# A change to a kernel

A Trainium2 kernel in raw Bass. Each change is traced through the code before it is run; then its result is given, and at the end why.

## The inputs

From the reference program:

~~~python
D_MODEL = 1024
BATCH = 1
SEQ = 256
DEPTH = 2
EPS = 1e-6
MIX_W = 512
N_BRANCH = 4
A_HEADS = 4
A_V_DIM = MIX_W // A_HEADS
A_QK_DIM = A_V_DIM // 2
ATTN_Q_BLOCK = 128
B_HEADS = 4
B_HEAD_DIM = MIX_W // B_HEADS
MOBA_BLOCK = 256
MOBA_TOPK = 3
MOBA_Q_CHUNK = 16
C_WIDTH = MIX_W
C_GROUPS = 8
C_GROUP_DIM = C_WIDTH // C_GROUPS
C_CONV = 4
LRU_C = 8.0
D_HEADS = 4
D_HEAD_DIM = MIX_W // D_HEADS
D_CONV = 4
DELTA_CHUNK = 64
IN_SIZES = (MIX_W, MIX_W, MIX_W,
            MIX_W, MIX_W, MIX_W,
            C_WIDTH, C_WIDTH,
            MIX_W, MIX_W, MIX_W, MIX_W,
            D_HEADS, D_HEADS)
IN_COLS = sum(IN_SIZES)
FFN_DENSE = 2816
N_EXPERTS = 8
TOP_K = 2
FFN_EXPERT = 3584
N_DENSE = (DEPTH + 1) // 2
N_MOE = DEPTH // 2
kernel_name = "hybrid_gated_parallel_mixers_moe"
~~~

The reference program's inputs, by name, type and shape:

~~~text
x: float32 [1, 256, 1024]
norm_mix: float32 [2, 1024]
norm_ffn: float32 [2, 1024]
norm_final: float32 [1024]
w_in: float32 [2, 1024, 6152]
lam_q1: float32 [2, 64]
lam_k1: float32 [2, 64]
lam_q2: float32 [2, 64]
lam_k2: float32 [2, 64]
a_subln: float32 [2, 128]
c_conv_w: float32 [2, 4, 512]
c_conv_b: float32 [2, 512]
c_w_a: float32 [2, 8, 64, 64]
c_b_a: float32 [2, 8, 64]
c_w_x: float32 [2, 8, 64, 64]
c_b_x: float32 [2, 8, 64]
c_lambda: float32 [2, 512]
d_conv_w: float32 [2, 4, 1536]
d_A_log: float32 [2, 4]
d_dt_bias: float32 [2, 4]
d_norm: float32 [2, 128]
w_gate: float32 [2, 1024, 4, 1024]
b_gate: float32 [2, 4, 1024]
w_branch: float32 [2, 4, 512, 1024]
w_out: float32 [2, 1024, 1024]
ffn_w1: float32 [1, 1024, 2816]
ffn_w3: float32 [1, 1024, 2816]
ffn_w2: float32 [1, 2816, 1024]
router: float32 [1, 1024, 8]
moe_w1: float32 [1, 8, 1024, 3584]
moe_w3: float32 [1, 8, 1024, 3584]
moe_w2: float32 [1, 8, 3584, 1024]
~~~

## The kernel

This version passes the check below. Parts that the changes do not touch are left out, as marked.

~~~python
import math
from contextlib import ExitStack
import concourse.bass as bass
from concourse import mybir
F32 = mybir.dt.float32
F32R = mybir.dt.float32r
I32 = mybir.dt.int32
ALU = mybir.AluOpType
ACT = mybir.ActivationFunctionType
AX = mybir.AxisListType.X
P = 128
LAYERS, SEQ, DM = 2, 256, 1024
TT = SEQ // P
KD = DM // P
MIX = 512
# ... lines 16 to 19 left out
UC = 256
UNIT = KD * UC
MIX_SLOTS, FFN_SLOTS = 2, 6
NEG = -1.0e30
LRU_C = 8.0
EXPERTS, TOP_K = 8, 2
FFN, FFE = 2816, 3584
CHUNK = UC
DENSE_CHUNKS, MOE_CHUNKS = FFN // CHUNK, FFE // CHUNK
OVERFLOWS = (TOP_K * SEQ) // (P + 1)
PASSES = EXPERTS + OVERFLOWS
# ... lines 31 to 36 left out
C_IDENT, C_ONES, C_TRI, C_TRIX, C_CAUSAL, C_NEGT = 0, 128, 256, 384, 512, 768
# ... lines 38 to 41 left out
C_COLS = C_HALF + 32
# ... lines 43 to 52 left out
class Order:
    def __init__(self, eng, own):
        self.eng, self.own, self.count, self.open = eng, own, {}, []
    def run(self, ins, sem=None):
        sem = self.own if sem is None else sem
        ins.then_inc(sem, 1)
        self.count[sem.name] = self.count.get(sem.name, 0) + 1
        if sem not in self.open:
            self.open.append(sem)
    def settle(self):
        for sem in self.open:
            self.eng.wait_ge(sem, self.count[sem.name])
        self.open = []
    def step(self, ins, sem=None):
        self.run(ins, sem)
        self.settle()
def mixer_schedule():
# ... lines 70 to 94 left out
    for j in range(BRANCHES * 4):
        out.append(("branch", j))
        if j % 4 == 0 and j < 12:
            out.append(("stage", j // 4 + 1))
    out += [("out", j) for j in range(DM // UC)]
    return out
def product3(pe, out, operands, n, hi_ready=None, lo_ready=None, count=0):
    for i, (a, b) in enumerate(((0, 0), (0, 1), (1, 0))):
        for k in range(n):
            if k % (n // 2) == 0 and b == 0 and count:
                pe.wait_ge(lo_ready if a else hi_ready, count + k // (n // 2))
            lhsT, rhs = operands(a, b, k)
            last = pe.matmul(out, lhsT, rhs, start=(i == 0 and k == 0), stop=(i == 2 and k == n - 1))
    return last
def hybrid_trunk(nc, x, consts, params, cdiag, mix_units, dense_units, moe_units, norm_final, out):
    with ExitStack() as ctx:
        def sb(name, shape, dt=F32):
            return ctx.enter_context(nc.sbuf_tensor(name, shape, dt))
# ... lines 113 to 117 left out
        con = sb("con", [P, C_COLS])
        par = sb("par", [P, P_COLS])
        h = sb("h", [P, TT, DM])
        raw = [sb(f"raw{i}", [P, UNIT])[:, :] for i in range(MIX_SLOTS)]
        w_hi = [sb(f"w_hi{i}", [P, UNIT])[:, :].bitcast(F32R) for i in range(2)]
# ... lines 123 to 128 stand in the diff
        work_c = sb("work_c", [P, 6, NB, SEQ])
        work_d = sb("work_d", [P, 12 * (SEQ + 3)])
        work_e = sb("work_e", [P, 3, NB * SEQ])
        dcv = sb("dcv", [P, 12, SEQ])
        zt = sb("zt", [P, TT, MIX])
        dexp = sb("dexp", [P, TT, HEADS, P])
        sm = sb("sm", [P, 2, 2, SEQ])
        wT = sb("wT", [P, 2, SEQ])
        def in_gates(b0, b1):
            return gates[:, b0:b1, :].rearrange("p k t -> p (k t)")
        xs = in_gates(0, 8).rearrange("p (a d) -> p a d", a=TT)
# ... lines 140 to 142 left out
        cpad = in_gates(24, 29)[:, 0:NB * (SEQ + 3)].rearrange("p (b t) -> p b t", b=NB)
        dtmp, dusel = (in_gates(b, b + 4).rearrange("p (t h d) -> p t h d", t=TT, h=HEADS) for b in (24, 28))
        ot = zt[:, :, :].rearrange("p t (h d) -> p t h d", h=HEADS)
        banks_all = ctx.enter_context(nc.psum_tensor("banks_all", [P, 8, 512], F32))
        psum = [banks_all[:, i, :] for i in range(8)]
        ident = con[:, C_IDENT:C_IDENT + P]
# ... lines 149 to 162 left out
        def heads_of(view):
            return view.rearrange("p (t h d) -> p t h d", t=TT, h=HEADS)
# ... lines 165 to 174 left out
        oT = [view.rearrange("p (b t) -> p b t", b=NB) if view is not None else oT_c[:, :, :]
              for view in (work_e[:, 0, :], work_e[:, 1, :], None, work_e[:, 2, :])]
        staged = [(x_hi[:, 0:NB, :], x_lo[:, 0:NB, :]),
                  tuple(v.rearrange("p (b t) -> p b t", b=NB) for v in (st_hi, st_lo))]
        ffn_raw = raw + [work_c[:, 2 * i:2 * i + 2, :, :].rearrange("p a b t -> p (a b t)") for i in range(3)]
        ffn_raw += [dcv[:, 0:8, :].rearrange("p b t -> p (b t)")]
# ... lines 181 to 186 stand in the diff
        xsel = in_gates(16, 20).rearrange("p (k s) -> p k s", k=KD)
        yexp = in_gates(20, 24)
        at = [0]
# ... lines 190 to 203 left out
        def cols2(n):
            at2[0] += n
            return work_d[:, at2[0] - n:at2[0]]
        lg, eq, one1, one2, pick, gsel, member, vslot = (cols2(16) for _ in range(8))
# ... lines 208 to 216 stand in the diff
            sp_arg sp_exp c_conv_ready c_gates_psum c_tanh c_a_t c_coef c_sqrt c_gelu_arg c_gelu_tanh
            ba_psum ba_cols ba_act dg_ready
            d_conv_ready d_tanh_ready d_silu_ready d_tok_psum d_tok_ready d_ss_ready d_rs_ready
            d_unit_ready d_back_psum d_T_ready d_cum_psum d_gcum_ready d_args_ready d_exp_ready d_ub_ready
            d_kk_psum d_u_ready d_xy_init dusel_ready inv_p_psum inv_p_ready inv_x_psum xy_ready
            r0_ready v0_psum v0_ready s_psum s_ready ks_psum ks_taken r1_ready v1_psum v1_ready
            o_psum o_ss_ready o_rs_ready z_tanh d_out_ready d_oT_psum
            at_s_psum at_s_taken at_max_ready at_exp_ready at_w_ready at_t_psum at_t_ready at_o_psum
# ... lines 225 to 230 stand in the diff
        for name in names.split():
            S[name] = sem(name)
        slot_loaded = [sem(f"slot_loaded{i}") for i in range(FFN_SLOTS)]
        def clear_semaphores():
            nums = sorted(s.num for s in sem_list)
            assert nums == list(range(nums[0], nums[-1] + 1))
            with nc.Block() as block:
                @block.sync
                def _(sp):
                    sp.sem_clear(range(nums[0], nums[-1] + 1))
        with nc.Block() as block:
            @block.sync
            def _(sp):
                sp.dma_start(con[:, :], consts).then_inc(S["in_loaded"], 16)
                sp.dma_start(h[:, :, :], x.rearrange("(t p) d -> p t d", p=P)).then_inc(S["in_loaded"], 16)
                sp.wait_ge(S["in_loaded"], 32)
        clear_semaphores()
        def norm_act(act, o):
            for t in range(TT):
                o.run(act.activation(in_gates(8, 12), h[:, t, :], ACT.Square,
                                     scale=DM ** -0.5, accum_out=ss[:, t:t + 1]), S["sumsq_ready"])
# ... lines 252 to 279 left out
        def norm_split_act(act, o):
            for t in range(TT):
                for q in range(2):
                    act.wait_ge(S["xraw_ready"], 2 * t + q + 1)
                    cut = (slice(None), slice(4 * q, 4 * q + 4), slice(t * P, (t + 1) * P))
                    o.run(act.activation(x_hi[cut], xraw[cut], ACT.Copy), S["x_hi_ready"])
        def norm_split_dve(dve, o):
            for t in range(TT):
                for q in range(2):
                    dve.wait_ge(S["x_hi_ready"], 2 * t + q + 1)
                    dve.wait_ge(S["xraw_ready"], 2 * t + q + 1)
                    cut = (slice(None), slice(4 * q, 4 * q + 4), slice(t * P, (t + 1) * P))
                    o.run(dve.tensor_tensor(x_lo[cut], xraw[cut], x_hi[cut].bitcast(F32), ALU.subtract),
                          S["x_lo_ready"])
        def softplus_dve(dve, o, n, sem_arg, sem_exp, count):
# ... lines 295 to 297 left out
            dve.wait_ge(sem_exp, count)
# ... lines 299 to 313 left out
        def mixer_block(layer):
            with nc.Block() as block:
                @block.sync
                def _(sp):
# ... lines 318 to 321 left out
                    for u in range(MIX_UNITS):
                        if u >= MIX_SLOTS:
                            sp.wait_ge(S["unit_lo"], 2 * (u - MIX_SLOTS) + 2)
                        sp.dma_start(raw[u % MIX_SLOTS],
                                     mix_units[bass.ds(layer, 1), u, :, :].rearrange("l p c -> p (l c)")
                                     ).then_inc(slot_loaded[u % MIX_SLOTS], 16)
                @block.tensor
                def _(pe):
                    def unit(u, k):
                        return [w[u % 2].rearrange("p (k c) -> p k c", k=k) for w in (w_hi, w_lo)]
                    def proj(j):
# ... lines 333 to 339 left out
                        if U_Z <= u < U_A or u in (16, 17, 22, 23):
                            def operands(a, b, k):
                                return x[b][:, k, f * P:(f + 1) * P], w[a][:, k, :]
                        else:
                            def operands(a, b, k):
# ... lines 345 to 563 left out
                def _(act):
# ... lines 565 to 567 left out
                    def split_hi(half):
                        u, f = divmod(half, 2)
                        if u < MIX_UNITS:
                            if u >= 2:
                                act.wait_ge(S["unit_done"], u - 1)
                            act.wait_ge(slot_loaded[u % MIX_SLOTS], 16 * (u // MIX_SLOTS + 1))
                            cut = (slice(None), slice(f * UNIT // 2, (f + 1) * UNIT // 2))
                            copy(w_hi[u % 2][cut], raw[u % MIX_SLOTS][cut], S["unit_hi"])
# ... lines 576 to 587 left out
                    def proj(j):
# ... lines 589 to 614 left out
                        else:
                            for f in range(2):
                                b = 2 * (u - U_GATE) + f
                                ins = act.activation(gates[:, b, :], bank[:, f, :], ACT.Tanh,
# ... lines 619 to 653 left out
                    def d_tok(part):
                        if part == 0:
                            d_tanh(2)
                        for n in ((0, 1, 2, 3), (4, 5))[part]:
# ... lines 658 to 660 left out
                            copy((qtok, ktok, vtok)[g][:, t], hb(psum[3 + n % 5]), S["d_tok_ready"],
                                 scale=0.5 if g == 2 else 1.0)
# ... lines 663 to 774 left out
                def _(dve):
                    o = Order(dve, S["dve_own"])
                    TMPD = dtmp
                    def split_lo(half):
                        u, f = divmod(half, 2)
                        if u < MIX_UNITS:
                            dve.wait_ge(S["unit_hi"], half + 1)
                            cut = (slice(None), slice(f * UNIT // 2, (f + 1) * UNIT // 2))
                            o.run(dve.tensor_tensor(w_lo[u % 2][cut], raw[u % MIX_SLOTS][cut],
                                                    w_hi[u % 2][cut].bitcast(F32),
                                                    ALU.subtract), S["unit_lo"])
# ... lines 786 to 813 left out
                    def conv(dst, src, w, n0, n1, bias, ready):
                        for tap in range(TAPS):
                            for b in range(n0, n1):
                                col = w[:, b * TAPS + tap:b * TAPS + tap + 1]
                                if tap == 0 and bias is None:
                                    ins = dve.tensor_scalar(dst[:, b, :], src[:, b, 0:SEQ], col, None, ALU.mult)
                                elif tap == 0:
                                    ins = dve.tensor_scalar(dst[:, b, :], src[:, b, 0:SEQ], col, bias[:, b:b + 1],
                                                            ALU.mult, ALU.add)
                                else:
                                    ins = dve.scalar_tensor_tensor(dst[:, b, :], src[:, b, tap:tap + SEQ], col,
# ... lines 825 to 976 left out
                    def at_s(i):
# ... lines 978 to 988 left out
                        scale = (64 if b == 0 else P) ** -0.5
# ... lines 990 to 1013 left out
                    def at_oT(b):
# ... lines 1015 to 1026 left out
                        else:
                            o.settle()
                            dve.sem_inc(S["a_out_ready"], 1)
# ... lines 1030 to 1082 left out
        AHEAD = 2
        def over_chunks(eng, n, step):
            with eng.Fori(0, n // 2) as j:
                step(2 * j, 0, j)
                step(2 * j + 1, 1, j)
            if n % 2:
                step(n - 1, 0, n // 2)
        def load_chunk(sp, source, base, base_half):
            def step(c, half, j):
                sp.wait_ge(S["h13_psum"], base + c + 1)
                for i in range(2):
                    sp.dma_start(ffn_raw[3 * half + i], source(3 * c + i)).then_inc(slot_loaded[3 * half + i], 16)
                sp.wait_ge(S["w2_used"], base + c + 1)
                sp.dma_start(ffn_raw[3 * half + 2], source(3 * c + 2)).then_inc(slot_loaded[3 * half + 2], 16)
            return step
        def pe_chunks(pe, n, base, base_half, xT, width, product):
            def up(c, half, j):
                pe.wait_ge(S["f_hT_ready"], base + c + 1)
                for i in range(2):
                    pe.wait_ge(slot_loaded[3 * half + i], (base_half + j + 1) * 16)
                    w = ffn_raw[3 * half + i].rearrange("p (k c) -> p k c", k=KD)
                    for f in range(2):
                        for k in range(KD):
                            last = pe.matmul(psum[2 * half + i][:, f * width:(f + 1) * width],
                                             w[:, k, f * P:(f + 1) * P], xT[:, k, :], start=(k == 0),
                                             stop=(k == KD - 1))
                last.then_inc(S["h13_psum"], 1)
            def down(c, half, j, first=False, final=False):
                pe.wait_ge(S["f_hT_ready"], base + c + AHEAD + 1)
                pe.wait_ge(slot_loaded[3 * half + 2], (base_half + j + 1) * 16)
                w = ffn_raw[3 * half + 2].rearrange("p (f c) -> p f c", f=2)
                for f in range(2):
                    last = product(hT[half][:, f * width:(f + 1) * width], w[:, f, :], first and f == 0,
                                   final and f == 1)
                last.then_inc(S["w2_used"], 1)
            up(0, 0, 0)
            up(1, 1, 0)
            down(0, 0, 0, first=True)
            with pe.Fori(0, (n - 2) // 2) as j:
                up(2 * j + 2, 0, j + 1)
                down(2 * j + 1, 1, j)
                up(2 * j + 3, 1, j + 1)
                down(2 * j + 2, 0, j + 1)
            if n % 2:
                up(n - 1, 0, n // 2)
                down(n - 2, 1, n // 2 - 1)
                down(n - 1, 0, n // 2, final=True)
            else:
                down(n - 1, 1, n // 2 - 1, final=True)
        def act_chunk(act, base, width):
            def step(c, half, j):
                act.wait_ge(S["h13_psum"], base + c + AHEAD + 1)
                act.wait_ge(S["f_hT_ready"], base + c + 1)
                act.activation(fth[half][:, 0:2 * width], psum[2 * half][:, 0:2 * width], ACT.Tanh,
                               scale=0.5).then_inc(S["f_tanh"], 1)
            return step
        def dve_chunk(dve, base, width):
            def step(c, half, j):
                n = 2 * width
                dve.wait_ge(S["f_tanh"], base + c + 1)
                dve.scalar_tensor_tensor(fs[half][:, 0:n], fth[half][:, 0:n], 1.0, psum[2 * half][:, 0:n],
                                         ALU.add, ALU.mult).then_inc(S["f_h_ready"], 1)
                dve.wait_ge(S["w2_used"], base + c + 1)
                dve.wait_ge(S["f_h_ready"], base + c + 1)
                dve.tensor_tensor(hT[half][:, 0:n], fs[half][:, 0:n], psum[2 * half + 1][:, 0:n],
                                  ALU.mult).then_inc(S["f_hT_ready"], 1)
            return step
        def dense_block():
            with nc.Block() as block:
                @block.sync
                def _(sp):
                    over_chunks(sp, DENSE_CHUNKS, load_chunk(
                        sp, lambda u: dense_units[bass.ds(u, 1), :, :].rearrange("l p c -> p (l c)"), 0, 0))
                    sp.wait_ge(S["w2_used"], DENSE_CHUNKS + AHEAD)
                @block.tensor
                def _(pe):
                    pe.sem_inc(S["h13_psum"], AHEAD)
                    pe.sem_inc(S["w2_used"], AHEAD)
                    norm_pe(pe)
                    pe.wait_ge(S["xraw_ready"], 4)
                    def product(lhsT, w, first, final):
                        for t in range(TT):
                            for n in range(2):
                                last = pe.matmul(psum[4 + 2 * t + n][:, :], lhsT[:, t * P:(t + 1) * P],
                                                 w[:, n * 512:(n + 1) * 512], start=first, stop=final)
                        return last
                    pe_chunks(pe, DENSE_CHUNKS, 0, 0, xraw, SEQ, product)
                @block.scalar
                def _(act):
                    norm_act(act, Order(act, S["act_own"]))
                    over_chunks(act, DENSE_CHUNKS, act_chunk(act, 0, SEQ))
# ... lines 1174 to 1177 left out
                def _(dve):
                    o = Order(dve, S["dve_own"])
                    dve.sem_inc(S["f_hT_ready"], AHEAD)
                    norm_dve(dve, o, par_of("norm_ffn"))
                    over_chunks(dve, DENSE_CHUNKS, dve_chunk(dve, 0, SEQ))
                    dve.wait_ge(S["w2_used"], DENSE_CHUNKS + AHEAD)
                    for t in range(TT):
                        for n in range(2):
                            v = h[:, t, n * 512:(n + 1) * 512]
# ... lines 1187 to 1210 stand in the diff
                    for t in range(TT):
                        for k in range(KD):
                            last = pe.matmul(psum[0][:, 8 * t:8 * t + 8], xraw[:, k, t * P:(t + 1) * P], r[:, k, :],
                                             start=(k == 0), stop=(k == KD - 1))
# ... lines 1215 to 1217 left out
                    pe.matmul(psum[1][:, 0:8], trix, m[:, 0, :], start=True, stop=True)
                    pe.matmul(psum[1][:, 8:16], ones, m[:, 0, :], start=True, stop=False)
                    pe.matmul(psum[1][:, 8:16], trix, m[:, 1, :], start=False, stop=True)
# ... lines 1221 to 1284 stand in the diff
                    erev = con[:, C_EREV:C_EREV + EXPERTS]
                    def te(c):
                        return c.rearrange("p (t e) -> p t e", t=TT)
                    def each_t(row):
                        return row.unsqueeze(1).to_broadcast([P, TT, EXPERTS])
                    def each_e(c):
                        return c.unsqueeze(2).to_broadcast([P, TT, EXPERTS])
                    def best(src, value, chosen):
                        o.step(dve.tensor_reduce(value, te(src), AX, ALU.max))
                        o.step(dve.tensor_tensor(te(eq), te(src), each_e(value), ALU.is_equal))
                        o.step(dve.tensor_tensor(te(eq), te(eq), each_t(erev), ALU.mult))
                        o.step(dve.tensor_reduce(fi, te(eq), AX, ALU.max))
                        o.step(dve.tensor_tensor(te(chosen), each_t(erev), each_e(fi), ALU.is_equal))
# ... lines 1298 to 1303 left out
                    o.step(dve.tensor_tensor(dm, m1, m0, ALU.subtract), S["rt_arg"])
# ... lines 1305 to 1314 left out
                    o.step(dve.tensor_scalar(over, psum[1][:, 16:24], float(P), None, ALU.is_gt))
                    o.step(dve.memset(onesE, 1.0))
                    o.step(dve.tensor_tensor_scan(incl, onesE, over, 0.0, ALU.mult, ALU.add))
                    o.step(dve.tensor_tensor(pos, incl, over, ALU.subtract))
                    so = slot_of.rearrange("p (t q) -> p t q", t=TT)
                    go = gate_of.rearrange("p (t q) -> p t q", t=TT)
# ... lines 1321 to 1327 stand in the diff
                        o.step(dve.scalar_tensor_tensor(sq, pos, float(q), over, ALU.is_equal, ALU.mult))
                        o.step(dve.tensor_tensor(tmp8, sq, eidx, ALU.mult))
                        o.step(dve.tensor_reduce(table[:, EXPERTS + q:EXPERTS + q + 1], tmp8, AX, ALU.add))
                        for src, dst, shift in ((vslot, so, -float(P)), (gsel, go, 0.0)):
                            o.step(dve.tensor_tensor(te(pick), te(src), each_t(sq), ALU.mult))
                            o.step(dve.tensor_reduce(fi, te(pick), AX, ALU.add))
# ... lines 1334 to 1366 stand in the diff
            with nc.If(layer < 1):
                dense_block()
            with nc.Else():
                moe_block()
            clear_semaphores()
        with nc.Block() as block:
            gain_row = raw[0][:, 0:DM]
            @block.sync
            def _(sp):
                sp.dma_start(gain_row, norm_final).then_inc(S["in_loaded"], 16)
                for t in range(TT):
                    sp.wait_ge(S["xs_ready"], t + 1)
                    sp.dma_start(out[t * P:(t + 1) * P, :], xs[:, t, :]).then_inc(S["out_stored"], 16)
                sp.wait_ge(S["out_stored"], TT * 16)
# ... lines 1381 to 1477 left out
~~~

## The check

Each version is built for the chip and then run in the instruction-level simulator with its race detector on. The run must end, and the outputs must be finite and agree with the reference within bounds. A version can fail by a data race, a semaphore race, a deadlock, NaN or inf, wrong values, a read of memory that it has not written, or a refusal by the build. The simulator fills memory that was never written with NaN and refuses most reads of bytes that still belong to an earlier tile.

## Change 1, to the kernel above

~~~diff
--- before.py
+++ after.py
@@ -123,6 +123,8 @@
         w_lo = [sb(f"w_lo{i}", [P, UNIT])[:, :].bitcast(F32R) for i in range(2)]
         x_hi, x_lo = (sb(n, [P, KD, SEQ])[:, :, :].bitcast(F32R) for n in ("x_hi", "x_lo"))
         st_hi, st_lo = (sb(n, [P, 4 * SEQ])[:, :].bitcast(F32R) for n in ("st_hi", "st_lo"))
+        ht_hi, ht_lo = ([v[:, i * CHUNK:(i + 1) * CHUNK].bitcast(F32R) for i in range(2)]
+                        for v in (sb("ht_hi", [P, 2 * CHUNK]), sb("ht_lo", [P, 2 * CHUNK])))
         small = sb("small", [P, 512])
         gates = sb("gates", [P, BRANCHES * KD, SEQ])
         oT_c = sb("oT_c", [P, NB, SEQ])
@@ -181,6 +183,10 @@
         hT = [dexp[:, :, :, :].rearrange("p t h d -> p (t h d)")[:, i * 512:(i + 1) * 512] for i in range(2)]
         fth = [in_gates(28, 32)[:, i * 512:(i + 1) * 512] for i in range(2)]
         fs = [in_gates(24, 28)[:, i * 512:(i + 1) * 512] for i in range(2)]
+        hf = [zt[:, i, 0:CHUNK] for i in range(2)]
+        w_parts = [(w_hi[0], w_lo[0]), (w_hi[1], w_lo[1]),
+                   tuple(v.rearrange("p k t -> p (k t)") for v in (x_hi, x_lo))]
+        xsel_hi, xsel_lo = (v.rearrange("p (k s) -> p k s", k=KD) for v in (st_hi, st_lo))
         sel = sm[:, 0, :, 0:P]
         selg = sm[:, 1, :, 0:P]
         selgT = wT[:, 0, :]
@@ -208,9 +214,9 @@
         m0, m1, dm, em, p0, p1, fi = (cols2(2) for _ in range(7))
         cnt, over, pos, incl, tmp8, onesE = (cols2(EXPERTS) for _ in range(6))
         selq = cols2(OVERFLOWS * EXPERTS)
-        slot_of, gate_of = cols2(TT * PASSES), cols2(TT * PASSES)
-        table = cols2(PASSES + 1)
-        table_i = sb("table_i", [P, PASSES + 1], I32)
+        slot_of, gate_of = cols2(TT * (PASSES + 1)), cols2(TT * (PASSES + 1))
+        table = cols2(PASSES + 2)
+        table_i = sb("table_i", [P, PASSES + 2], I32)
         names = """in_loaded small_loaded act_own dve_own pool_own
             sumsq_ready rstd_ready xs_ready xT_psum xraw_ready x_hi_ready x_lo_ready
             unit_hi unit_lo unit_done proj_evac st_hi_ready st_lo_ready acc_hi_ready acc_lo_ready
@@ -225,6 +231,8 @@
             at_o_taken a_ss_ready a_rs_ready a_out_ready at_oT_psum lam_arg lam_exp
             c_out_ready oA_ready oB_ready oD_ready br_psum br_taken acc_ready out_psum
             h13_psum f_tanh f_h_ready f_hT_ready y_psum w13_used w2_used f_out_taken
+            h1_psum h3_psum hT_psum f_s_ready f_hi_ready f_lo_ready
+            w1_hi w1_lo w3_hi w3_lo w2_hi w2_lo xsel_ready xsel_hi_ready xsel_lo_ready
             rt_psum rt_arg rt_exp rt_member rank_psum table_ready
             sel_ready gather_psum gather_ready selT_psum selT_ready y_ready scat_psum scat_taken out_stored"""
         S = {}
@@ -1187,24 +1195,41 @@
                             o.run(dve.scalar_tensor_tensor(v, psum[4 + 2 * t + n][:, :], 0.5, v, ALU.mult, ALU.add))
                     o.settle()
         def moe_block():
-            n_passes = PASSES
+            n = MOE_CHUNKS
+            kinds = ("w1", "w3", "w2")
+            def half_of(view, f):
+                return view[:, f * UNIT // 2:(f + 1) * UNIT // 2]
             with nc.Block() as block:
                 @block.sync
                 def _(sp):
+                    def load(row, i, slot):
+                        sp.dma_start(ffn_raw[2 * i + slot], moe_units[row, :, :].rearrange("l p c -> p (l c)")
+                                     ).then_inc(slot_loaded[2 * i + slot], 16)
+                    def load_chunk_of(expert, c, q, slot):
+                        for i, kind in enumerate(kinds):
+                            sp.wait_ge(S[kind + "_lo"], 2 * q - 2)
+                            load(bass.ds((expert * n + c) * 3 + i, 1), i, slot)
+                    for c in range(2):
+                        for i in range(3):
+                            load(slice(3 * c + i, 3 * c + i + 1), i, c)
                     sp.wait_ge(S["table_ready"], 1)
-                    total = sp.value_load(table_i[0:1, PASSES:PASSES + 1], min_val=EXPERTS, max_val=PASSES)
-                    with sp.Fori(0, n_passes) as p:
+                    total = sp.value_load(table_i[0:1, PASSES + 1:PASSES + 2], min_val=EXPERTS, max_val=PASSES)
+                    with sp.Fori(0, PASSES) as p:
                         expert = sp.value_load(table_i[0:1, bass.ds(p, 1)], min_val=0, max_val=EXPERTS - 1)
+                        after = sp.value_load(table_i[0:1, bass.ds(p + 1, 1)], min_val=0, max_val=EXPERTS - 1)
                         with sp.If(p < total):
-                            over_chunks(sp, MOE_CHUNKS, load_chunk(
-                                sp, lambda u: moe_units[bass.ds(expert * (3 * MOE_CHUNKS) + u, 1), :, :]
-                                .rearrange("l p c -> p (l c)"), p * MOE_CHUNKS, p * (MOE_CHUNKS // 2)))
+                            with sp.Fori(0, (n - 2) // 2) as j:
+                                for k in range(2):
+                                    load_chunk_of(expert, 2 * j + 2 + k, p * n + 2 * j + 2 + k, k)
+                            for k in range(2):
+                                load_chunk_of(after, k, p * n + n + k, k)
                         with sp.Else():
                             sp.nop()
+                    for slot in slot_loaded:
+                        sp.wait_ge(slot, total * (n // 2 * 16) + 16)
                 @block.tensor
                 def _(pe):
-                    pe.sem_inc(S["h13_psum"], AHEAD)
-                    pe.sem_inc(S["w2_used"], AHEAD)
+                    pe.sem_inc(S["w2_used"], 1)
                     norm_pe(pe)
                     pe.wait_ge(S["xraw_ready"], 4)
                     r = par_of("router").rearrange("p (k e) -> p k e", k=KD)
@@ -1221,64 +1246,159 @@
                     pe.matmul(psum[1][:, 16:24], ones, m[:, 0, :], start=True, stop=False)
                     pe.matmul(psum[1][:, 16:24], ones, m[:, 1, :], start=False, stop=True).then_inc(S["rank_psum"], 1)
                     pe.wait_ge(S["table_ready"], 1)
-                    total = pe.value_load(table_i[0:1, PASSES:PASSES + 1], min_val=EXPERTS, max_val=PASSES)
-                    with pe.Fori(0, n_passes) as p:
+                    total = pe.value_load(table_i[0:1, PASSES + 1:PASSES + 2], min_val=EXPERTS, max_val=PASSES)
+                    def gather(p):
+                        for k in range(KD):
+                            for t in range(TT):
+                                last = pe.matmul(psum[6 + k // 4][:, (k % 4) * P:(k % 4 + 1) * P],
+                                                 xs[:, t, k * P:(k + 1) * P], sel[:, t, :], start=(t == 0),
+                                                 stop=(t == TT - 1))
+                        last.then_inc(S["gather_psum"], 1)
+                    def scatter(t, p):
+                        pe.wait_ge(S["y_ready"], p * 2 + 2)
+                        pe.wait_ge(S["selT_ready"], p + 1)
+                        pe.wait_ge(S["scat_taken"], p * 4 + 2 * t + 2)
+                        for m in range(2):
+                            last = pe.matmul(psum[6 + m][:, :], selgT[:, t * P:(t + 1) * P],
+                                             yexp[:, m * 512:(m + 1) * 512], start=True, stop=True)
+                        last.then_inc(S["scat_psum"], 1)
+                    def up(i, par_, q):
+                        w = [v.rearrange("p (k c) -> p k c", k=KD) for v in w_parts[i]]
+                        x = (xsel_hi, xsel_lo)
+                        product3(pe, psum[par_][:, i * CHUNK:(i + 1) * CHUNK],
+                                 lambda a, b, k: (x[b][:, k, :], w[a][:, k, :]), KD,
+                                 S[kinds[i] + "_hi"], S[kinds[i] + "_lo"], q * 2 + 1
+                                 ).then_inc(S[("h1_psum", "h3_psum")[i]], 1)
+                    def turn(par_, q):
+                        pe.wait_ge(S["f_h_ready"], q + 1)
+                        for f in range(2):
+                            last = pe.transpose(psum[2 + par_][:, f * P:(f + 1) * P], hf[par_][:, f * P:(f + 1) * P],
+                                                ident)
+                        last.then_inc(S["hT_psum"], 1)
+                    def down(par_, q, first=False, final=False):
+                        w = [v.rearrange("p (f c) -> p f c", f=2) for v in w_parts[2]]
+                        x = (ht_hi[par_], ht_lo[par_])
+                        pe.wait_ge(S["f_lo_ready"], q + 1)
+                        for i, (a, b) in enumerate(((0, 0), (0, 1), (1, 0))):
+                            for f in range(2):
+                                if b == 0:
+                                    pe.wait_ge(S["w2_lo" if a else "w2_hi"], q * 2 + f + 1)
+                                for m in range(2):
+                                    last = pe.matmul(psum[4 + m][:, :], x[b][:, f * P:(f + 1) * P],
+                                                     w[a][:, f, m * 512:(m + 1) * 512],
+                                                     start=first and i == 0 and f == 0, stop=final and i == 2 and f == 1)
+                        last.then_inc(S["w2_used"], 1)
+                    def step(par_, q):
+                        up(0, par_, q)
+                        turn(1 - par_, q - 1)
+                        up(1, par_, q)
+                        down(1 - par_, q - 1)
+                    pe.wait_ge(S["sel_ready"], 1)
+                    gather(0)
+                    with pe.Fori(0, PASSES) as p:
                         with pe.If(p < total):
-                            pe.wait_ge(S["sel_ready"], p + 1)
-                            pe.wait_ge(S["scat_taken"], p * 4 + 4)
-                            for k in range(KD):
-                                for t in range(TT):
-                                    last = pe.matmul(psum[6 + k // 4][:, (k % 4) * P:(k % 4 + 1) * P],
-                                                     xs[:, t, k * P:(k + 1) * P], sel[:, t, :], start=(t == 0),
-                                                     stop=(t == TT - 1))
-                            last.then_inc(S["gather_psum"], 1)
+                            q0 = p * n
+                            pe.wait_ge(S["xsel_lo_ready"], p * 2 + 2)
+                            up(0, 0, q0)
+                            scatter(0, p)
+                            up(1, 0, q0)
+                            scatter(1, p)
+                            up(0, 1, q0 + 1)
+                            turn(0, q0)
+                            pe.wait_ge(S["scat_taken"], p * 4 + 6)
                             for t in range(TT):
-                                last = pe.transpose(psum[4][:, t * P:(t + 1) * P], selg[:, t, :], ident)
+                                last = pe.transpose(psum[6][:, t * P:(t + 1) * P], selg[:, t, :], ident)
                             last.then_inc(S["selT_psum"], 1)
-                            pe.wait_ge(S["gather_ready"], p * 2 + 2)
-                            pe.wait_ge(S["selT_ready"], p + 1)
-                            def product(lhsT, w, first, final):
-                                for n in range(2):
-                                    last = pe.matmul(psum[4 + n][:, :], lhsT, w[:, n * 512:(n + 1) * 512],
-                                                     start=first, stop=final)
-                                return last
-                            pe_chunks(pe, MOE_CHUNKS, p * MOE_CHUNKS, p * (MOE_CHUNKS // 2), xsel, P, product)
-                            pe.wait_ge(S["y_ready"], p * 2 + 2)
-                            for t in range(TT):
-                                if t == 1:
-                                    pe.wait_ge(S["scat_taken"], p * 4 + 6)
-                                for n in range(2):
-                                    last = pe.matmul(psum[6 + n][:, :], selgT[:, t * P:(t + 1) * P],
-                                                     yexp[:, n * 512:(n + 1) * 512], start=True, stop=True)
-                                last.then_inc(S["scat_psum"], 1)
+                            up(1, 1, q0 + 1)
+                            down(0, q0, first=True)
+                            with pe.Fori(0, (n - 2) // 2) as j:
+                                for k in range(2):
+                                    step(k, q0 + 2 * j + 2 + k)
+                            pe.wait_ge(S["sel_ready"], p + 2)
+                            pe.wait_ge(S["selT_ready"], p + 2)
+                            gather(p + 1)
+                            turn(1, q0 + n - 1)
+                            down(1, q0 + n - 1, final=True)
                         with pe.Else():
                             pe.nop()
+                    for t in range(TT):
+                        scatter(t, total)
                 @block.scalar
                 def _(act):
                     norm_act(act, Order(act, S["act_own"]))
+                    def split_hi(i, q, slot, loads):
+                        act.wait_ge(slot_loaded[2 * i + slot], loads * 16)
+                        for f in range(2):
+                            act.activation(half_of(w_parts[i][0], f), half_of(ffn_raw[2 * i + slot], f),
+                                           ACT.Copy).then_inc(S[kinds[i] + "_hi"], 1)
+                    for i in range(2):
+                        split_hi(i, 0, 0, 1)
+                    for m in range(2):
+                        act.activation(yexp[:, m * 512:(m + 1) * 512], con[:, 0:512], ACT.Copy,
+                                       scale=0.0).then_inc(S["y_ready"], 1)
+                    act.activation(selgT, con[:, 0:SEQ], ACT.Copy, scale=0.0).then_inc(S["selT_ready"], 1)
                     act.wait_ge(S["rt_arg"], 1)
                     act.activation(em, dm, ACT.Exp).then_inc(S["rt_exp"], 1)
                     act.wait_ge(S["table_ready"], 1)
-                    total = act.value_load(table_i[0:1, PASSES:PASSES + 1], min_val=EXPERTS, max_val=PASSES)
-                    with act.Fori(0, n_passes) as p:
+                    total = act.value_load(table_i[0:1, PASSES + 1:PASSES + 2], min_val=EXPERTS, max_val=PASSES)
+                    def xsel_split(p):
+                        for m in range(2):
+                            act.wait_ge(S["xsel_ready"], p * 2 + m + 1)
+                            act.activation(xsel_hi[:, 4 * m:4 * m + 4, :], xsel[:, 4 * m:4 * m + 4, :],
+                                           ACT.Copy).then_inc(S["xsel_hi_ready"], 1)
+                    def hidden_hi(par_, q):
+                        act.wait_ge(S["hT_psum"], q + 1)
+                        act.activation(ht_hi[par_], psum[2 + par_][:, 0:CHUNK], ACT.Copy).then_inc(S["f_hi_ready"], 1)
+                    def step(par_, q, pairs, first=False, p=None):
+                        act.wait_ge(S["h1_psum"], q + 1)
+                        act.activation(fth[par_][:, 0:CHUNK], psum[par_][:, 0:CHUNK], ACT.Tanh,
+                                       scale=0.5).then_inc(S["f_tanh"], 1)
+                        if not first:
+                            hidden_hi(1 - par_, q - 1)
+                        split_hi(0, q + 1, 1 - par_, pairs + 1 + par_)
+                        act.wait_ge(S["h3_psum"], q + 1)
+                        split_hi(1, q + 1, 1 - par_, pairs + 1 + par_)
+                        act.wait_ge(S["w2_used"], q + 1)
+                        split_hi(2, q, par_, pairs + 1)
+                    xsel_split(0)
+                    with act.Fori(0, PASSES) as p:
                         with act.If(p < total):
+                            q0, pairs = p * n, p * (n // 2)
+                            step(0, q0, pairs, first=True)
+                            step(1, q0 + 1, pairs)
                             act.wait_ge(S["selT_psum"], p + 1)
-                            act.activation(selgT, psum[4][:, 0:SEQ], ACT.Copy).then_inc(S["selT_ready"], 1)
-                            over_chunks(act, MOE_CHUNKS, act_chunk(act, p * MOE_CHUNKS, P))
-                            act.wait_ge(S["w2_used"], p * MOE_CHUNKS + MOE_CHUNKS + AHEAD)
-                            for n in range(2):
-                                act.activation(yexp[:, n * 512:(n + 1) * 512], psum[4 + n][:, :],
+                            act.activation(selgT, psum[6][:, 0:SEQ], ACT.Copy).then_inc(S["selT_ready"], 1)
+                            with act.Fori(0, (n - 2) // 2) as j:
+                                for k in range(2):
+                                    step(k, q0 + 2 * j + 2 + k, pairs + j + 1)
+                            hidden_hi(1, q0 + n - 1)
+                            xsel_split(p + 1)
+                            act.wait_ge(S["w2_used"], q0 + n + 1)
+                            for m in range(2):
+                                act.activation(yexp[:, m * 512:(m + 1) * 512], psum[4 + m][:, :],
                                                ACT.Copy).then_inc(S["y_ready"], 1)
                         with act.Else():
                             act.nop()
                 @block.gpsimd
                 def _(pool):
                     norm_pool(pool, Order(pool, S["pool_own"]))
+                    pool.wait_ge(S["table_ready"], 1)
+                    total = pool.value_load(table_i[0:1, PASSES + 1:PASSES + 2], min_val=EXPERTS, max_val=PASSES)
+                    with pool.Fori(0, PASSES) as p:
+                        with pool.If(p < total):
+                            with pool.Fori(0, n // 2) as j:
+                                for k in range(2):
+                                    for f in range(2):
+                                        pool.wait_ge(S["w2_hi"], (p * n + 2 * j + k) * 2 + f + 1)
+                                        pool.tensor_tensor(half_of(w_parts[2][1], f), half_of(ffn_raw[4 + k], f),
+                                                           half_of(w_parts[2][0], f).bitcast(F32),
+                                                           ALU.subtract).then_inc(S["w2_lo"], 1)
+                        with pool.Else():
+                            pool.nop()
                 @block.vector
                 def _(dve):
                     o = Order(dve, S["dve_own"])
-                    dve.sem_inc(S["f_hT_ready"], AHEAD)
-                    dve.sem_inc(S["scat_taken"], 4)
+                    dve.sem_inc(S["scat_taken"], 2)
                     norm_dve(dve, o, par_of("norm_ffn"))
                     o.settle()
                     eidx = con[:, C_EIDX:C_EIDX + EXPERTS]
@@ -1321,7 +1441,10 @@
                     o.run(dve.tensor_copy(so[:, :, 0:EXPERTS], te(vslot)))
                     o.run(dve.tensor_copy(go[:, :, 0:EXPERTS], te(gsel)))
                     o.run(dve.tensor_copy(table[:, 0:EXPERTS], eidx))
-                    o.run(dve.tensor_scalar(table[:, PASSES:PASSES + 1], incl[:, EXPERTS - 1:EXPERTS], float(EXPERTS),
+                    o.run(dve.memset(so[:, :, PASSES:PASSES + 1], -1.0))
+                    o.run(dve.memset(go[:, :, PASSES:PASSES + 1], 0.0))
+                    o.run(dve.memset(table[:, PASSES:PASSES + 1], 0.0))
+                    o.run(dve.tensor_scalar(table[:, PASSES + 1:PASSES + 2], incl[:, EXPERTS - 1:EXPERTS], float(EXPERTS),
                                             None, ALU.add))
                     for q in range(OVERFLOWS):
                         sq = selq[:, q * EXPERTS:(q + 1) * EXPERTS]
@@ -1334,33 +1457,85 @@
                             o.step(dve.tensor_scalar(dst[:, :, EXPERTS + q], fi, shift, None, ALU.add))
                     o.settle()
                     o.step(dve.tensor_copy(table_i[:, :], table), S["table_ready"])
-                    total = dve.value_load(table_i[0:1, PASSES:PASSES + 1], min_val=EXPERTS, max_val=PASSES)
+                    total = dve.value_load(table_i[0:1, PASSES + 1:PASSES + 2], min_val=EXPERTS, max_val=PASSES)
                     iota = con[:, C_IOTA:C_IOTA + P]
                     gain = par_of("norm_ffn")
-                    with dve.Fori(0, n_passes) as p:
+                    def select(p):
+                        for t in range(TT):
+                            dve.tensor_scalar(sel[:, t, :], iota, so[:, t, bass.ds(p, 1)], None, ALU.is_equal)
+                        for t in range(TT):
+                            ins = dve.tensor_scalar(selg[:, t, :], iota, so[:, t, bass.ds(p, 1)],
+                                                    go[:, t, bass.ds(p, 1)], ALU.is_equal, ALU.mult)
+                        ins.then_inc(S["sel_ready"], 1)
+                    def xsel_gain(p):
+                        dve.wait_ge(S["gather_psum"], p + 1)
+                        for m in range(2):
+                            dve.tensor_tensor(xsel[:, 4 * m:4 * m + 4, :],
+                                              psum[6 + m][:, :].rearrange("p (k s) -> p k s", k=4),
+                                              gain[:, 4 * m:4 * m + 4].unsqueeze(2).to_broadcast([P, 4, P]),
+                                              ALU.mult).then_inc(S["xsel_ready"], 1)
+                    def xsel_split(p):
+                        for m in range(2):
+                            dve.wait_ge(S["xsel_hi_ready"], p * 2 + m + 1)
+                            cut = (slice(None), slice(4 * m, 4 * m + 4), slice(None))
+                            dve.tensor_tensor(xsel_lo[cut], xsel[cut], xsel_hi[cut].bitcast(F32),
+                                              ALU.subtract).then_inc(S["xsel_lo_ready"], 1)
+                    def split_lo(i, q, slot):
+                        for f in range(2):
+                            dve.wait_ge(S[kinds[i] + "_hi"], q * 2 + f + 1)
+                            dve.tensor_tensor(half_of(w_parts[i][1], f), half_of(ffn_raw[2 * i + slot], f),
+                                              half_of(w_parts[i][0], f).bitcast(F32),
+                                              ALU.subtract).then_inc(S[kinds[i] + "_lo"], 1)
+                    def hidden_lo(par_, q):
+                        dve.wait_ge(S["f_hi_ready"], q + 1)
+                        dve.tensor_tensor(ht_lo[par_], psum[2 + par_][:, 0:CHUNK], ht_hi[par_].bitcast(F32),
+                                          ALU.subtract).then_inc(S["f_lo_ready"], 1)
+                    def scatter_add(t, p):
+                        dve.wait_ge(S["scat_psum"], p * 2 + t + 1)
+                        for m in range(2):
+                            v = h[:, t, m * 512:(m + 1) * 512]
+                            dve.scalar_tensor_tensor(v, psum[6 + m][:, :], 0.5, v, ALU.mult,
+                                                     ALU.add).then_inc(S["scat_taken"], 1)
+                    def step(par_, q, first_pass=None):
+                        dve.wait_ge(S["f_tanh"], q + 1)
+                        dve.scalar_tensor_tensor(fs[par_][:, 0:CHUNK], fth[par_][:, 0:CHUNK], 1.0,
+                                                 psum[par_][:, 0:CHUNK], ALU.add, ALU.mult
+                                                 ).then_inc(S["f_s_ready"], 1)
+                        if first_pass is None:
+                            hidden_lo(1 - par_, q - 1)
+                        split_lo(0, q + 1, 1 - par_)
+                        if first_pass is not None:
+                            scatter_add(0, first_pass)
+                        dve.wait_ge(S["h3_psum"], q + 1)
+                        dve.wait_ge(S["f_s_ready"], q + 1)
+                        dve.tensor_tensor(hf[par_], fs[par_][:, 0:CHUNK], psum[par_][:, CHUNK:2 * CHUNK],
+                                          ALU.mult).then_inc(S["f_h_ready"], 1)
+                        split_lo(1, q + 1, 1 - par_)
+                        if first_pass is not None:
+                            scatter_add(1, first_pass)
+                    select(0)
+                    for i in range(2):
+                        split_lo(i, 0, 0)
+                    xsel_gain(0)
+                    xsel_split(0)
+                    with dve.Fori(0, PASSES) as p:
                         with dve.If(p < total):
-                            for t in range(TT):
-                                dve.tensor_scalar(sel[:, t, :], iota, so[:, t, bass.ds(p, 1)], None, ALU.is_equal)
-                            for t in range(TT):
-                                ins = dve.tensor_scalar(selg[:, t, :], iota, so[:, t, bass.ds(p, 1)],
-                                                        go[:, t, bass.ds(p, 1)], ALU.is_equal, ALU.mult)
-                            ins.then_inc(S["sel_ready"], 1)
+                            q0 = p * n
+                            step(0, q0, first_pass=p)
+                            step(1, q0 + 1)
                             dve.wait_ge(S["gather_psum"], p + 1)
-                            for q in range(2):
-                                dve.tensor_tensor(xsel[:, 4 * q:4 * q + 4, :],
-                                                  psum[6 + q][:, :].rearrange("p (k s) -> p k s", k=4),
-                                                  gain[:, 4 * q:4 * q + 4].unsqueeze(2).to_broadcast([P, 4, P]),
-                                                  ALU.mult).then_inc(S["gather_ready"], 1)
-                            over_chunks(dve, MOE_CHUNKS, dve_chunk(dve, p * MOE_CHUNKS, P))
-                            dve.wait_ge(S["scat_taken"], p * 4 + 4)
-                            for t in range(TT):
-                                dve.wait_ge(S["scat_psum"], p * 2 + t + 1)
-                                for n in range(2):
-                                    v = h[:, t, n * 512:(n + 1) * 512]
-                                    dve.scalar_tensor_tensor(v, psum[6 + n][:, :], 0.5, v, ALU.mult,
-                                                             ALU.add).then_inc(S["scat_taken"], 1)
+                            dve.wait_ge(S["selT_psum"], p + 1)
+                            select(p + 1)
+                            with dve.Fori(0, (n - 2) // 2) as j:
+                                for k in range(2):
+                                    step(k, q0 + 2 * j + 2 + k)
+                            xsel_gain(p + 1)
+                            hidden_lo(1, q0 + n - 1)
+                            xsel_split(p + 1)
                         with dve.Else():
                             dve.nop()
+                    for t in range(TT):
+                        scatter_add(t, total)
         with nc.Fori(0, LAYERS) as layer:
             mixer_block(layer)
             clear_semaphores()
~~~

### Trace

1. Hunks in order.
 - Buffers: adds `ht_hi`, `ht_lo` ([128,512] fp32 each, 4 KiB a partition together).
 - Views: `hf` in `zt`; `w_parts` over `w_hi`, `w_lo`, `x_hi`, `x_lo`; `xsel_hi`, `xsel_lo` over `st_hi`, `st_lo`.
 - Tables: slot and gate tables get `PASSES + 1` columns. `table` gets `PASSES + 2`, with the total at index 12.
 - Fifteen semaphore names are added.
 - `moe_block`, SP: weights are prefetched two chunks ahead, across the change of expert too.
 - PE: gather, up, turn, down and scatter are pipelined. Banks 0/1 hold up, 2/3 the transposes, 4/5 the y sums, 6/7 gather, scatter and selT.
 - ACT: hi splits, tanh, yexp. Pool: w2 lo split. DVE: select, lo splits, gating, scatter-add.

2. Constants: n = 14, `OVERFLOWS` = 512 // 129 = 3, `PASSES` = 11. The reads at `p + 1` reach column 11, which the new memsets fill (-1, 0, 0). If total < 11, column total is an overflow row with `sq` zero, so the slot is -128 and nothing is selected. Every read column is written.

3. Loads. Each slot gets one prologue load, six in the inner loop and one for `after`: 1 + 7 per pass. The final wait `total * (n // 2 * 16) + 16` matches. Could a load overwrite a chunk still being split? Chunk q waits `2 * q - 2` on the `_lo` semaphore, which means all halves through q-2, the previous user of that slot. For q=2 this is 2 and for q=15 it is 28. The lo split also follows the hi split, so both readers are done, with one DMA in flight per slot.

4. Weight splits. `split_hi(0, q+1)` follows `act.wait_ge(S["h1_psum"], q + 1)`, so PE has finished w1 of q. w3 follows `h3_psum`. w2 of q waits `w2_used` >= q+1: the initial 1 covers q=0, and down(q-1) raises it to q+1. The Pool w2_lo write follows `w2_hi`, hence the earlier down too. Slot counts: for par 0 chunk q+1 is the same pair (pairs+1), for par 1 the next pair (pairs+2). They match.

5. Deadlock, first pass. ACT zeroes yexp and selgT, giving `y_ready` 2 and `selT_ready` 1. DVE selects, PE gathers, and both xsel splits follow. scatter(0,0) needs `scat_taken` 2, the initial value. scatter(1,0) needs 4, supplied by `scatter_add(0, 0)`. The selT transposes need 6, supplied by `scatter_add(1, 0)`. ACT then reaches `split_hi(2, 0)`, Pool makes `w2_lo` 2, and down(0) can run. At the pass end `sel_ready` 2 and `selT_ready` 2 came earlier. gather(1), then turn of chunk 13, feed `hidden_hi`, then down and yexp. For chunk 15, w2 waits `w2_lo` 28, which is Pool's chunk 13. No cycle appears, and the trailing scatter(total) and `scatter_add(t, total)` pair up.

6. The removed DVE wait on `scat_taken` ordered one pass's h writes before the next pass's reads. Now scatter(0,p+1) on PE waits 4p+6, all of pass p's adds, and DVE waits its `scat_psum`. That chain restores the order.

7. Banks 6/7 at the end: can scatter(0,total) overwrite gather(total) while DVE reads it? It waits `y_ready` 2·total+2. ACT increments that only after `xsel_split(p + 1)` waited for both `xsel_ready` increments, so the reads are over.

8. Banks 2/3 and the hidden buffers. turn(q) comes after down(q-2) on PE, which waited `f_lo_ready` q-1, so both readers of that bank finished. `fth`, `fs` and `hf` reuse is covered because up(0,q) comes after turn(q-2), which waited `f_h_ready` q-1. Banks 4/5 are overwritten by the next pass only after scatter waited `y_ready`.

9. Banks 0/1. `up` writes `psum[par_][:, i * CHUNK:(i + 1) * CHUNK]`: w1 takes columns 0-255 and w3 columns 256-511, 1024 B each, together one 2 KiB bank. The earlier code gave the two products separate banks, `psum[2 * half + i]`, and signalled only after both. Now `h1_psum` fires after w1 alone. ACT then issues tanh from `psum[par_][:, 0:CHUNK]` and DVE reads the same columns for `fs`. What holds up(1) on PE until those reads end?

10. First trip, q=0. After up(0,0,0), PE runs scatter(0,0), whose waits (`y_ready` 2, `selT_ready` 1, `scat_taken` 2) are all already met, then up(1,0,0). That waits `w3_hi` and `w3_lo` 1 and 2, produced before the loop by `split_hi(1, 0, 0, 1)` and `split_lo(1, 0, 0)`. None depends on `f_tanh` 1 or `f_s_ready` 1.

11. Middle trip, q=4, bank 0. Between up(0,4) and up(1,4) stands turn(1,3), which waits `f_h_ready` 4, from chunk 3. `w3_hi` 9 and 10 come from ACT's step for chunk 3, before tanh(4). `w3_lo` 9 and 10 come from DVE's step 3, before `fs` of 4. So w3's 24 matmuls write bank 0, all four quadrants, while ACT and then DVE may read it. Chunk 13 in bank 1 is the same: turn of 12 gives no order either.

12. Disjoint columns do not close this. The Trainium skill's PSUM page says two engines on one bank and quadrant at the same time collide even at disjoint columns, raise an error and corrupt reads, and that guarding must be by bank × quadrant. ACT against DVE in this bank is ordered by `f_tanh`; PE against either is not.

13. Remaining places. `count` in `product3` is now a register expression tested for truth; the builder's treatment is not shown. Lines 140 to 142, which appear to place `xraw`, are left out, so the early yexp write cannot be checked against it. The Pool subtract touches SBUF only. The 4 KiB growth cannot be totalled because `P_COLS` is left out.

14. Values, space and waits show no visible fault. The one failure that follows from printed lines is in steps 9 to 12: an unordered PE write and ACT/DVE read of one PSUM bank, possible on every chunk from the first. The forecast is a data race by bank conflict. The doubt is whether the detector judges by bank or by bytes; by bytes the version would probably pass.

Verdict before the run: it fails with a data race (chance of passing: 36 in 100).

### Result

The version was refused by the build.

~~~text
ValueError: Cannot take boolean of RuntimeValue at compile time! Try & or | instead
  line 1230, in moe_block: @block.tensor
  line 1302, in _: up(0, 0, q0)
  line 1268, in up: product3(pe, psum[par_][:, i * CHUNK:(i + 1) * CHUNK],
  line 104, in product3: if k % (n // 2) == 0 and b == 0 and count:
~~~

## Trying a fix

Step 13 named this truth test. Message line 1302 passes `q0`, line 1268 hands on `q * 2 + 1`, and line 104 takes its boolean while building. The added call's `count` set it off. A repair must always wait for a register count; this one also keeps plain 0 as no wait.

~~~diff
--- before.py
+++ after.py
@@ -102,5 +102,5 @@
     for i, (a, b) in enumerate(((0, 0), (0, 1), (1, 0))):
         for k in range(n):
-            if k % (n // 2) == 0 and b == 0 and count:
+            if k % (n // 2) == 0 and b == 0 and (not isinstance(count, int) or count > 0):
                 pe.wait_ge(lo_ready if a else hi_ready, count + k // (n // 2))
             lhsT, rhs = operands(a, b, k)
~~~

The Python type now decides first, so a register expression is never tested for truth, and integer counts behave as before. No wait, count or byte of space is added to an existing call. The hidden risk is the one of steps 9 to 12: PE writes the w3 columns while ACT or DVE reads the w1 columns of the same bank. A detector that judges by bytes would pass it; one that judges by bank would not. Chance of passing: 60 in 100.

The patched version failed with a data race.

~~~text
PsumBankConflict: PSUM bank conflict (core 0): Activation READ(banks_all) and the earlier PE WRITE(banks_all) both use PSUM bank 0, partitions 0-31, and nothing orders them: the earlier instruction is PE instruction #6338 and engine Activation is only synchronized with PE instructions through #6321. Two engines may not access one 2048-byte PSUM bank within the same 32-partition quadrant at the same time, reads included and whether or not their bytes overlap (here partitions 0-127 on PE and 0-127 on Activation): the bank is one single-ported RAM per partition and the hardware does not arbitrate. On trn2 the NEFF runs to completion and NRT reports TRAINIUM_NC_ERROR_TYPE_PSUM_COLLISION (NRT_EXEC_COMPLETED_WITH_ERR, code 1004), a colliding read can return corrupted data and a colliding Activation or DVE write is mostly dropped; measured for every pairing of a PE write, an Activation read or write and a DVE read or write in one block, clean across quadrants and across banks. Order the two with a semaphore wait, or put them on different banks. (neuron-cc's scheduler fences such pairs, in a
~~~

### A second try, on top of the first

The build fault is gone; a second fault that it hid now shows, the one of steps 9 to 12. The message, cut at its end, says ACT reads bank 0 while ordered with PE only through #6321, and PE #6338 writes that bank. Those are likely the last w1 matmul and a w3 matmul. `up` puts both products into `psum[par_]`, and `h1_psum` releases tanh after w1. PE goes on to `up(1, ...)`, whose waits cover only w3's halves. The change's packing of both products into one bank set it off. PE must wait until both readers of the w1 columns are done. `f_s_ready` q + 1 tells that, since `fs` follows `f_tanh`. Banks 2 to 7 are taken, so a wait inside `up` serves every call.

~~~diff
--- before.py
+++ after.py
@@ -1266,4 +1266,6 @@
                         w = [v.rearrange("p (k c) -> p k c", k=KD) for v in w_parts[i]]
                         x = (xsel_hi, xsel_lo)
+                        if i == 1:
+                            pe.wait_ge(S["f_s_ready"], q + 1)
                         product3(pe, psum[par_][:, i * CHUNK:(i + 1) * CHUNK],
                                  lambda a, b, k: (x[b][:, k, :], w[a][:, k, :]), KD,
~~~

Each w3 product now follows both tanh and `fs` of its chunk, and `turn` already keeps the next w1 product behind `hf`. The new risk is a cycle. Inside a pass the `fs` of q needs w1 of q, w3 of q - 1 and `down` of q - 2; the first chunk of a later pass also needs `down` of q - 1 and the gather, and the next chunks the scatters and the selT transposes; all are earlier on PE, so none appears. DVE waits for each `f_s_ready` count before its next increment. Banks 2 to 7 trace as ordered; left-out lines and the values remain the doubt. Chance of passing: 77 in 100.

The patched version passed the check.

The pass confirms that the truth test, then the bank overlap, stopped the earlier versions; the patched version was not run on a chip. The two patches together cure both, giving up the overlap of a chunk's w3 matmuls with its tanh and `fs`; the split of `h1_psum` and `h3_psum` stays. The try chose the wait because banks 2 to 7 are taken; the message also allows "put them on different banks". No hunk was run alone.

## Why change 1 failed

Two rules decide the case. A runtime value has no truth value while Python builds the kernel; the first message states it. Before the change, `moe_block` went through `pe_chunks`, which does not use `product3`, so no printed call gave the helper a loop-dependent `count`.

The second message states the other: two engines may not use one PSUM bank in the same quadrant at once, whatever their bytes. Before the change, tanh waited for `h13_psum`, raised only after both products.

The trace in hindsight. Step 13 reached the line that stopped the build: "`count` in `product3` is now a register expression tested for truth; the builder's treatment is not shown." It then let the matter drop, and step 14 did not count it as a failure. The kernel itself branches on such values through `pe.If(p < total)`, not through a Python `if`. Following `up(0, 0, q0)` into `product3` with that in mind would have put a possible refusal by the build ahead of any race. Step 14's forecast of a data race, and its "by bytes the version would probably pass", are false for that version: the build refused it before any race could be judged.

Steps 9 to 12 named the second fault, and they hold: once the build went through, the run reported it. That also settles the doubt of step 14, for the detector judges two engines' accesses to PSUM by bank and quadrant, not by bytes. The patched version keeps both products in one bank and closes the gap with the wait for `f_s_ready` q + 1.

To carry over. When a change starts passing a loop-dependent value to a helper written for Python integers, read every use of that parameter in the helper. An `if`, `and` or default-zero test on it is decided while the kernel is built, and this builder refuses to take the boolean of a runtime value. When a change splits one completion signal into two, check that a reader released by the first shares no PSUM bank quadrant with another engine's writes still to come before the second, unless a wait orders those writes after the read.
